# Move the computation of the fp16 low half of the transposed activations from VectorE to GpSimd, with new ordering for the staging buffers

A Trainium2 kernel in raw Bass, reviewed for correctness before it was run.

## The reference

~~~python
import jax, jax.numpy as jnp
from jax import lax
import numpy as np
D_MODEL = 1024
BATCH = 1
SEQ = 2048
DEPTH = 1
DEC_BATCH = 8
DEC_SEQ = 8
PAST_LEN = 16384
PAGE_SIZE = 128
MIX_WIDTH = D_MODEL
CONV_WIDTH = MIX_WIDTH // 2
CONV_GROUPS = 8
CONV_K = 3
M_WIDTH = MIX_WIDTH - CONV_WIDTH
M_HEADS = 4
HEAD_DIM = M_WIDTH // M_HEADS
N_META = 16
CHUNK = 128
EPS = 1e-6
PROJ_SPLITS = [CONV_WIDTH, CONV_WIDTH, CONV_WIDTH, CONV_WIDTH,
               M_WIDTH, M_WIDTH, M_WIDTH, M_WIDTH, M_WIDTH,
               M_HEADS, M_HEADS]
PROJ_WIDTH = sum(PROJ_SPLITS)
kernel_name = 'hymba_conv_mlstm_decode_step'
def rmsnorm(x, g):
    xf = x.astype(jnp.float32)
    y = xf * lax.rsqrt(jnp.mean(xf * xf, axis=-1, keepdims=True) + EPS)
    return (y * g.astype(jnp.float32)).astype(x.dtype)
def short_conv(u, buf, w):
    T = u.shape[1]
    ucat = jnp.concatenate([buf.astype(u.dtype), u], axis=1)
    y = w[0] * ucat[:, 0:T]
    for j in range(1, CONV_K):
        y = y + w[j] * ucat[:, j:j + T]
    return y, ucat[:, -(CONV_K - 1):]
def mlstm_chunk(q, k, v, ig, lf, c_prev, n_prev, m_prev):
    L = q.shape[2]
    b = jnp.cumsum(lf, axis=-1)
    causal = jnp.tril(jnp.ones((L, L), dtype=bool))
    log_d = jnp.where(causal, b[..., :, None] - b[..., None, :] + ig[..., None, :], -jnp.inf)
    m_inter = b + m_prev[..., None]
    m_t = jnp.maximum(m_inter, jnp.max(log_d, axis=-1))
    d = jnp.exp(log_d - m_t[..., None])
    inter = jnp.exp(m_inter - m_t)
    s = jnp.einsum('bhjd,bhsd->bhjs', q, k) * d
    num = jnp.einsum('bhjs,bhsv->bhjv', s, v) + inter[..., None] * jnp.einsum('bhjd,bhdv->bhjv', q, c_prev)
    den = jnp.sum(s, axis=-1) + inter * jnp.einsum('bhjd,bhd->bhj', q, n_prev)
    h = num / jnp.maximum(jnp.abs(den), jnp.exp(-m_t))[..., None]
    m_new = m_t[..., -1]
    w_last = jnp.exp(log_d[..., -1, :] - m_new[..., None])
    decay = inter[..., -1]
    c_new = decay[..., None, None] * c_prev + jnp.einsum('bhs,bhsd,bhsv->bhdv', w_last, k, v)
    n_new = decay[..., None] * n_prev + jnp.einsum('bhs,bhsd->bhd', w_last, k)
    return h, (c_new, n_new, m_new)
def mlstm_seq(q, k, v, ig, lf, state):
    B, H, T, D = q.shape
    nf = T // CHUNK
    hs = []
    if nf > 0:
        def to_chunks(a):
            a = a[:, :, :nf * CHUNK]
            a = a.reshape(a.shape[:2] + (nf, CHUNK) + a.shape[3:])
            return jnp.moveaxis(a, 2, 0)
        def body(carry, xs):
            qc, kc, vc, ic, fc = xs
            h, new = mlstm_chunk(qc, kc, vc, ic, fc, *carry)
            return new, h
        state, hc = lax.scan(body, state, tuple(to_chunks(a) for a in (q, k, v, ig, lf)))
        hs.append(jnp.moveaxis(hc, 0, 2).reshape(B, H, nf * CHUNK, D))
    if T % CHUNK:
        s0 = nf * CHUNK
        h, state = mlstm_chunk(q[:, :, s0:], k[:, :, s0:], v[:, :, s0:], ig[:, :, s0:], lf[:, :, s0:], *state)
        hs.append(h)
    h = hs[0] if len(hs) == 1 else jnp.concatenate(hs, axis=2)
    return h, state
def mixer_layer(x, conv_buf, c0, n0, m0, lead, norm_gain, w_in, conv_w, b_igate, b_fgate, mh_norm_gain, w_out):
    B, T, _ = x.shape
    xn = rmsnorm(x, norm_gain)
    proj = jnp.einsum('btd,dp->btp', xn, w_in)
    gb, gc, hc, zc, q, k, v, o, zm, ig, fg = jnp.split(proj, np.cumsum(PROJ_SPLITS)[:-1].tolist(), axis=-1)
    yc, conv_new = short_conv(gc * hc, conv_buf, conv_w)
    y_conv = gb * yc * jax.nn.silu(zc)
    def heads(a):
        return a.astype(jnp.float32).reshape(B, T, M_HEADS, HEAD_DIM).transpose(0, 2, 1, 3)
    qh, kh, vh = heads(q), heads(k) * (HEAD_DIM ** -0.5), heads(v)
    igh = (ig + b_igate).astype(jnp.float32).transpose(0, 2, 1)
    lfh = jax.nn.log_sigmoid((fg + b_fgate).astype(jnp.float32)).transpose(0, 2, 1)
    state = (c0.astype(jnp.float32), n0.astype(jnp.float32), m0.astype(jnp.float32))
    if lead > 0:
        h_lead, state = mlstm_chunk(qh[:, :, :lead], kh[:, :, :lead], vh[:, :, :lead],
                                    igh[:, :, :lead], lfh[:, :, :lead], *state)
        h_rest, state = mlstm_seq(qh[:, :, lead:], kh[:, :, lead:], vh[:, :, lead:],
                                  igh[:, :, lead:], lfh[:, :, lead:], state)
        h = jnp.concatenate([h_lead, h_rest], axis=2)
    else:
        h, state = mlstm_seq(qh, kh, vh, igh, lfh, state)
    h = h * lax.rsqrt(jnp.mean(h * h, axis=-1, keepdims=True) + EPS)
    h = h.transpose(0, 2, 1, 3).reshape(B, T, M_WIDTH) * mh_norm_gain.astype(jnp.float32)
    y_m = (h.astype(x.dtype) * jax.nn.sigmoid(o)) * jax.nn.silu(zm)
    out = jnp.einsum('btw,wd->btd', jnp.concatenate([y_conv, y_m], axis=-1), w_out)
    c_new, n_new, m_new = state
    return x + out, (conv_new, c_new.astype(x.dtype), n_new.astype(x.dtype), m_new.astype(x.dtype))
def setup_inputs(seed: int = 0) -> dict:
    key = jax.random.key(seed)
    ks = jax.random.split(key, 16)
    f32 = jnp.float32
    return {
        'x_prompt': jax.random.normal(ks[0], (BATCH, SEQ, D_MODEL), f32),
        'x_sample': jax.random.normal(ks[1], (DEC_BATCH, DEC_SEQ, D_MODEL), f32),
        'state_conv': jax.random.normal(ks[2], (DEC_BATCH, CONV_K - 1, CONV_WIDTH), f32),
        'state_mlstm_c': 0.5 * jax.random.normal(ks[3], (DEC_BATCH, M_HEADS, HEAD_DIM, HEAD_DIM), f32),
        'state_mlstm_n': 0.5 * jax.random.normal(ks[4], (DEC_BATCH, M_HEADS, HEAD_DIM), f32),
        'state_mlstm_m': jax.random.normal(ks[5], (DEC_BATCH, M_HEADS), f32),
        'meta_tokens': jax.random.normal(ks[6], (N_META, D_MODEL), f32),
        'norm_gain': 1.0 + 0.05 * jax.random.normal(ks[7], (D_MODEL,), f32),
        'w_in': jax.random.normal(ks[8], (D_MODEL, PROJ_WIDTH), f32) * D_MODEL ** -0.5,
        'conv_w': jax.random.normal(ks[9], (CONV_K, CONV_WIDTH), f32) * CONV_K ** -0.5,
        'b_igate': 0.1 * jax.random.normal(ks[10], (M_HEADS,), f32),
        'b_fgate': jnp.linspace(3.0, 6.0, M_HEADS, dtype=f32) + 0.1 * jax.random.normal(ks[11], (M_HEADS,), f32),
        'mh_norm_gain': 1.0 + 0.05 * jax.random.normal(ks[12], (M_WIDTH,), f32),
        'w_out': jax.random.normal(ks[13], (MIX_WIDTH, D_MODEL), f32) * MIX_WIDTH ** -0.5,
        'final_norm_gain': 1.0 + 0.05 * jax.random.normal(ks[14], (D_MODEL,), f32),
    }
def reference(x_prompt, x_sample, state_conv, state_mlstm_c, state_mlstm_n, state_mlstm_m,
              meta_tokens, norm_gain, w_in, conv_w, b_igate, b_fgate, mh_norm_gain, w_out, final_norm_gain):
    weights = (norm_gain, w_in, conv_w, b_igate, b_fgate, mh_norm_gain, w_out)
    Bp = x_prompt.shape[0]
    meta = jnp.broadcast_to(meta_tokens.astype(x_prompt.dtype)[None], (Bp, N_META, D_MODEL))
    xp = jnp.concatenate([meta, x_prompt], axis=1)
    conv0 = jnp.zeros((Bp, CONV_K - 1, CONV_WIDTH), x_prompt.dtype)
    c0 = jnp.zeros((Bp, M_HEADS, HEAD_DIM, HEAD_DIM), jnp.float32)
    n0 = jnp.zeros((Bp, M_HEADS, HEAD_DIM), jnp.float32)
    m0 = jnp.zeros((Bp, M_HEADS), jnp.float32)
    xs = x_sample
    cs, ns, ms, bs = state_mlstm_c, state_mlstm_n, state_mlstm_m, state_conv
    for _ in range(DEPTH):
        xp, (conv0, c0, n0, m0) = mixer_layer(xp, conv0, c0, n0, m0, N_META, *weights)
        xs, (bs, cs, ns, ms) = mixer_layer(xs, bs, cs, ns, ms, 0, *weights)
    y_prompt = rmsnorm(xp[:, N_META:], final_norm_gain)
    y_sample = rmsnorm(xs, final_norm_gain)
    return (y_prompt, y_sample, conv0, c0, n0, m0, bs, cs, ns, ms)
_drawn_inputs = setup_inputs
def setup_inputs(seed=0):
    import zlib
    import numpy as np
    out = dict(_drawn_inputs(seed))
    spreads = {}
    factors = {'meta_tokens': 2.695, 'mh_norm_gain': 5.424}
    for name, (base, spread) in spreads.items():
        noise = np.random.default_rng([zlib.crc32(name.encode()), seed]).standard_normal(out[name].shape)
        drawn = base * np.exp(spread * noise) if base else spread * noise
        out[name] = __import__('jax').numpy.asarray(drawn.astype(out[name].dtype))
    for name, factor in factors.items():
        out[name] = (out[name] * factor).astype(out[name].dtype)
    return out
~~~

## The kernel before

This version passed the check below.

Parts that the change does not touch are left out, as marked.

~~~python
import concourse.bass as bass
from concourse import mybir
from contextlib import ExitStack
F32 = mybir.dt.float32
F16 = mybir.dt.float16
BF16 = mybir.dt.bfloat16
ALU = mybir.AluOpType
ACT = mybir.ActivationFunctionType
P = 128
D = 1024
KT = D // P
SEQ = 2048
META = 16
DB, DS = 8, 8
MIX = META + DB * DS
H = 4
CW = 512
NB, CH = 4, 4
BT = CH * P
NTOK = MIX + SEQ
EPS = 1e-6
NEG = -1.0e30
WS = 64.0
SK = float(P) ** -0.5
K, V, Q, GC, HC, GB, ZC, O, ZM = range(9)
NT = 9
TILE_COL = {GB: 0, GC: CW, HC: 2 * CW, ZC: 3 * CW, Q: 4 * CW, K: 5 * CW, V: 6 * CW, O: 7 * CW, ZM: 8 * CW}
IG_COL, FG_COL = 9 * CW, 9 * CW + H
GR = 32 + H
A_COL = 40
DV1 = P + 1
STATES_IN = DB * H + DB * 2 * H
STATES_OUT = STATES_IN + 3 * H
PARAMS = KT + 4 * H
STAGES = 3
XBUF = 3
SEGS = [(0, META)] + [(META + DS * i, DS) for i in range(DB)]
SAMPLE_ROUNDS = [(0, 3), (3, 6), (6, 8)]
T0_PRO = 2 + 2 * CH
T1_PRO = 4
X_HALF = {HC: (3,), GB: (5,), ZC: (7,)}
X_END = {V: (0,), Q: (1,), GC: (2,), HC: (4,), GB: (6,)}
X_SQUARE = {K: 0, Q: 1, GC: 2, HC: 3}
SPLIT_AT_HALF = {Q: (4,), GC: (5,), HC: (6,), GB: (7,), ZC: (8,)}
DVE_TURN = 61
ACT_TURN = 37
def t0_uses(b, first):
    names = []
    for t in range(NT):
        names += [("mix", t)] if b == 0 else []
        names += {V: [] if first and b == 0 else ["hT"], Q: ["kT"], GC: ["vT"]}.get(t, [])
        names += [("x", r) for r in X_HALF.get(t, ()) + X_END.get(t, ())] if first else []
    return names
def t1_uses(b, first):
    names = []
    for t in range(NT):
        names += {K: ["mix cols"] if b == 0 else [], Q: ["cols"]}.get(t, []) if first else []
        names += {Q: ["args"], GC: ["kv"], HC: ["score"], GB: ["num"], O: ["hT"]}.get(t, []) if b == 0 else []
        names += [("state", t - V)] if b == 1 and t in (V, Q, GC) else []
        names += {ZC: ["gates"], ZM: ["next cols"] if b == NB - 2 else []}.get(t, []) if first else []
    return names
def ordinal(uses, before, g, b, name, first):
# ... lines 63 to 101 left out
def build(nc, x_prompt, x_sample, state_conv, state_c, state_n, state_m, meta, norm_gain, w_in, conv_w,
# ... lines 103 to 105 left out
    with ctx:
        ctx.enter_context(nc.allow_non_contiguous_dma(reason="small parameters and states"))
        def sb(name, shape, dt=F32):
            return ctx.enter_context(nc.sbuf_tensor(name, shape, dt))
        def sem(name):
            return ctx.enter_context(nc.semaphore(name))
        xTh, xTl = sb("xTh", [P, KT, NTOK], F16), sb("xTl", [P, KT, NTOK], F16)
        Wh, Wl = sb("Wh", [P, NT, KT, P], F16), sb("Wl", [P, NT, KT, P], F16)
        Wg = sb("Wg", [P, KT, 64 + GR], F16)
        mparts = sb("mparts", [64 + H, NTOK], BF16)
        cols = sb("cols", [P, 1 + NB * CH, 5, H])
        decs = sb("decs", [P, DB, H])
        Woh, Wol = xTh[:, :, 0:D], xTl[:, :, 0:D]
        ybuf = [x[:, :, D + META:D + META + BT].rearrange("p k (s t) -> p k s t", s=2) for x in (xTh, xTl)]
        wst = [sb(f"wst{i}", [P, KT, P]) for i in range(STAGES)]
        result = [w[:, :, :].rearrange("p k c -> p (k c)") for w in wst[0:2]]
        wgst = sb("wgst", [P, KT, 2 * H])
        xs = [sb(f"xs{i}", [P, D]) for i in range(XBUF)]
        junk = sb("junk", [P, D], F16)
        xtmp = [sb(f"xtmp{i}", [P, BT]) for i in range(2)]
        fgain = sb("fgain", [P, D])
        ident, ones = sb("ident", [P, P]), sb("ones", [P, P])
# ... lines 128 to 172 left out
        bank = [ctx.enter_context(nc.psum_tensor(f"bank{i}", [P, BT], F32)) for i in range(8)]
        PB, T0, T1, A, S, N = bank[0:2], bank[2], bank[3], bank[4], bank[5], bank[6:8]
        T1_END = t1(H, 0, "args", False) - t1_uses(0, False).index("args")
        OUT = [bank[0:2], bank[4:6]]
# ... lines 177 to 182 left out
        x_sq, x_ms, x_rs, x_scaled = sem("x_sq"), sem("x_ms"), sem("x_rs"), sem("x_scaled")
        x_high, x_low = sem("x_high"), sem("x_low")
        tile_done, p_free = sem("tile_done"), [sem("p0_free"), sem("p1_free")]
        t0_full, t0_free, t1_full, t1_free = sem("t0_full"), sem("t0_free"), sem("t1_full"), sem("t1_free")
# ... lines 187 to 234 left out
        def _(sp):
# ... lines 236 to 245 left out
            def t0_after_x(unit):
                if unit <= CH:
                    return 2 * unit + 2
                b, c = divmod(unit - 1 - CH, CH)
                return t0(0, b, ("x", 2 * c + 1), True) + 1
            load_x(0)
# ... lines 252 to 268 left out
            for t in range(KT):
# ... lines 270 to 273 left out
                sp.dma_start(wst[t % STAGES][:, :, :],
                             w_out[:, t * P:(t + 1) * P].rearrange("(k p) c -> p k c", p=P)).then_inc(w_in_s[t % STAGES], 16)
            def load_y(slot, tok, n):
                for k in range(KT):
                    sp.dma_start(ybuf[slot][:, k, :, 0:n], y_mid[k, :, :, bass.ds(tok, n)]).then_inc(y_in[slot], 16)
            sp.dma_start(fgain[:, :], final_gain.rearrange("(o d) -> o d", o=1).broadcast_to([P, D])).then_inc(fg_in, 16)
            sp.wait_ge(mx_out_c, 16 * H)
# ... lines 281 to 289 left out
                    if c % 2 == 0:
                        slot = 1 - c // 2
                        sp.wait_ge(b_full, j * (2 * CH) + (0 if slot else 2))
                        load_y(slot, j * BT + (MIX + c * P), 2 * P)
                    i = (1 + c) % 2
                    sp.wait_ge(b_out, j * CH + c)
                    sp.dma_start(xs[i][:, :], x_prompt[0, bass.ds(j * BT + c * P, P), :]).then_inc(r_in[i], 16)
        @block.gpsimd
        def _(pool):
            made = [0]
            def step(ins):
                ins.then_inc(pool_step, 1)
                made[0] += 1
                pool.wait_ge(pool_step, made[0])
            pool.memset(biasg[:, :], 0.0).then_inc(bias_clear, 1)
            pool.wait_ge(bias_clear, 1)
            step(pool.memset(ident[:, :], 0.0))
            step(pool.affine_select(out=ident[:, :], in_=ident[:, :], compare_op=ALU.not_equal, fill=1.0, base=0,
                                    pattern=[[-1, P]], channel_multiplier=1))
            step(pool.memset(halves[:, :], -0.5))
            pool.memset(Wg[:, :, :], 0.0).then_inc(const, 1)
            pool.wait_ge(const, 1)
            def x_power(unit):
                n = MIX if unit == 0 else P
                pool.wait_ge(x_sq, unit + 1)
                pool.tensor_scalar(msx[0:n, unit:unit + 1], ssx[0:n, unit:unit + 1], 1.0 / D, EPS, ALU.mult, ALU.add).then_inc(x_ms, 1)
                pool.wait_ge(x_ms, unit + 1)
                pool.tensor_tensor(rsx[0:n, unit:unit + 1], msx[0:n, unit:unit + 1], halves[0:n, 0:1], ALU.pow).then_inc(x_rs, 1)
            x_power(0)
            x_power(1)
            step(pool.memset(ones[:, :], 1.0))
            step(pool.memset(trr, 0.0))
            step(pool.memset(mst[:, :], 0.0))
            for tile, first_of, rest, start in ((restart, chunks(restart[:, :]), 1.0, 0.0), (remix, samples(remix), 1.0, 0.0),
                                               (forget, forget[:, :].rearrange("p (b t) -> p b t", t=DS), 0.0, NEG)):
                step(pool.memset(tile[:, :], rest))
                step(pool.memset(first_of[:, :, 0], start))
            step(pool.memset(rows[0:32, :], 0.0))
            step(pool.memset(rows[32:GR, :], 1.0))
            pool.memset(mparts[:, :], 0.0).then_inc(rows_const, 1)
            pool.wait_ge(rows_const, 1)
            x_power(2)
            step(pool.memset(maskb[:, :], 0.0))
            step(pool.affine_select(out=maskb[:, :], in_=maskb[:, :], compare_op=ALU.is_ge, fill=NEG, base=0,
                                    pattern=[[1, P]], channel_multiplier=-1))
            step(pool.tensor_copy(mixmask[:, :], maskb[0:MIX, 0:MIX]))
            x_power(3)
            step(pool.memset(v1[:, :, P:DV1], 1.0))
            step(pool.memset(um[:, 0:2], 0.0))
            step(pool.memset(v1m[:, P:DV1], 1.0))
            step(pool.memset(rbm[:, :], 0.0))
            x_power(4)
            step(pool.memset(qm[:, :], 0.0))
            for at, n in SEGS[1:]:
                step(pool.affine_select(out=mixmask[:, at:at + n], in_=mixmask[:, at:at + n], compare_op=ALU.is_ge,
                                        fill=NEG, base=-at, pattern=[[0, n]], channel_multiplier=1))
            step(pool.memset(segind[:, :], 1.0))
            step(pool.affine_select(out=segind[:, :], in_=segind[:, :], compare_op=ALU.is_ge, fill=0.0, base=-META,
                                    pattern=[[-DS, DB]], channel_multiplier=1))
            pool.affine_select(out=segind[:, :], in_=segind[:, :], compare_op=ALU.is_ge, fill=0.0, base=META + DS - 1,
                               pattern=[[DS, DB]], channel_multiplier=-1).then_inc(const2, 1)
            pool.wait_ge(const2, 1)
            def store_y(g, b, part):
                done, out = ((yc_low, y_out_c), (ym_low, y_out_m))[part]
                pool.wait_ge(done, nth(g, b) + 1)
                dst = y_mid[bass.ds(g + H * part, 1), :, :, tok0(b):tok0(b) + BT].rearrange("k p s t -> p (k s) t")
                pool.dma_start(dst, yst[:, part, :, :]).then_inc(out, 16)
            def store_mixed(g, part):
                done, out = ((mx_yc_low, mx_out_c), (mx_ym_low, mx_out_m))[part]
                pool.wait_ge(done, g + 1)
                dst = y_mid[bass.ds(g + H * part, 1), :, :, 0:MIX].rearrange("k p s t -> p (k s) t")
                pool.dma_start(dst, ystm[:, part, :, :]).then_inc(out, 16)
            def pool_block(g, b, first):
                if first:
                    x_power(1 + CH * (b + 1))
                if not (first and b == 0):
                    store_y(g if b else g - 1, b - 1 if b else NB - 1, 1)
                if first:
                    for c in range(1, CH):
                        x_power(1 + CH * (b + 1) + c)
                if b == 0:
                    pool.wait_ge(mx_ms, g + 1)
                    pool.tensor_tensor(hm[:, 4:5], hm[:, 3:4], halves[0:MIX, 0:1], ALU.pow).then_inc(mx_rs, 1)
                    store_mixed(g, 0)
                if b == 1:
                    pool.wait_ge(mx_states, g + 1)
                    dst = c_s[:, bass.ds(g, 1), :, :].rearrange("b h d v -> d (b h) v")
                    pool.dma_start(dst, cs[:, :, 0:P]).then_inc(cs_out, 16)
                store_y(g, b, 0)
                pool.wait_ge(h_ms, nth(g, b) + 1)
                pool.tensor_tensor(hrs[:, :], hms[:, :], halves[:, :], ALU.pow).then_inc(h_rs, 1)
                if b == 0:
                    store_mixed(g, 1)
                if b == NB - 1:
                    pool.wait_ge(s_free, nth(g, b) * 3 + 3)
                    pool.dma_start(c_p[0, bass.ds(g, 1), :, :].rearrange("h d v -> d (h v)"), cn[:, 0:P]).then_inc(cn_out, 16)
            for b in range(NB - 1):
                pool_block(0, b, True)
            with pool.Fori(1, H) as g:
                pool_block(g - 1, NB - 1, False)
                for b in range(NB - 1):
                    pool_block(g, b, False)
            pool_block(H - 1, NB - 1, False)
            store_y(H - 1, NB - 1, 1)
            def b_tile(tile, n, c, dst):
                pool.wait_ge(b_ms, tile + 1)
                pool.tensor_tensor(rsx[0:n, c:c + 1], msx[0:n, c:c + 1], halves[0:n, 0:1], ALU.pow).then_inc(b_rs, 1)
                pool.wait_ge(b_out, tile + 1)
                pool.dma_start(dst, result[c % 2][0:n, :]).then_inc(b_store[c % 2], 16)
            pool.wait_ge(finals, 1)
            pool.dma_start(m_p.rearrange("o h -> h o"), mst[:, NB * CH + 1:NB * CH + 2]).then_inc(out_sem, 16)
            pool.dma_start(m_s.rearrange("b h -> h b"), smn[:, :]).then_inc(out_sem, 16)
# ... lines 402 to 417 left out
        def _(pe):
            mm = nc.tensor.matmul
            def split_product(out, wh, wl, k0, k1, tok, n):
                for k in range(k0, k1):
                    xh, xl = xTh[:, k, tok:tok + n], xTl[:, k, tok:tok + n]
                    mm(out, wh[:, k, :], xh, start=(k == 0), stop=False)
                    mm(out, wh[:, k, :], xl, start=False, stop=False)
# ... lines 425 to 430 left out
            def x_round(unit, r, count):
# ... lines 432 to 442 left out
                last.then_inc(t0_full, 1)
            def gates(rounds, tok, n, count):
                pe.wait_ge(x_low, rounds)
                use_t1(count)
                for k in range(KT):
                    if k:
                        mm(T1[0:GR, 0:n], Wg[:, k - 1, 0:GR], xTl[:, k - 1, tok:tok + n], start=False, stop=False)
                    if k == KT - 1:
                        mm(T1[0:GR, 0:n], Wg[:, k, 0:GR], xTl[:, k, tok:tok + n], start=False, stop=False)
                    last = mm(T1[0:64 + GR, 0:n], Wg[:, k, :], xTh[:, k, tok:tok + n], start=(k == 0), stop=(k == KT - 1))
                last.then_inc(t1_full, 1)
            def columns(units, n, count):
# ... lines 455 to 487 left out
            def at_half(g, b, t, first):
# ... lines 489 to 509 left out
                if first:
                    for r in X_HALF.get(t, ()):
                        x_round(1 + CH * (b + 1) + r // 2, r % 2, t0(g, b, ("x", r), first))
            def at_end(g, b, t, first):
                n = nth(g, b)
                if first:
                    for r in X_END.get(t, ()):
                        x_round(1 + CH * (b + 1) + r // 2, r % 2, t0(g, b, ("x", r), first))
                if t == Q:
# ... lines 519 to 645 left out
        def _(act):
# ... lines 647 to 657 left out
            def x_high_part(unit, r, count):
                n, tok = (MIX, 0) if unit == 0 else (P, MIX + (unit - 1) * P)
                i = 2 * unit + r
                act.wait_ge(t0_free, count + 1)
                mark(fn(xTh[:, 4 * r:4 * r + 4, tok:tok + n], xtmp[i % 2][:, 0:4 * n].rearrange("p (k t) -> p k t", k=4),
                   ACT.Copy).then_inc(x_high, 1), x_high, i + 1)
            def gate_logits(unit, n, count):
                act.wait_ge(t1_full, count + 1)
# ... lines 666 to 721 left out
            def at_half(g, b, t, first):
                if first and b == 0:
                    for tile in SPLIT_AT_HALF.get(t, ()):
                        split_w(0, tile)
                if t == V and not (first and b == 0):
# ... lines 727 to 734 left out
                if first:
                    for r in X_HALF.get(t, ()):
                        x_high_part(1 + CH * (b + 1) + r // 2, r % 2, t0(g, b, ("x", r), first))
                    if b == 0 and t == K:
# ... lines 739 to 813 left out
            def x_end(b, t, first):
                for r in X_END.get(t, ()) if first else ():
                    x_high_part(1 + CH * (b + 1) + r // 2, r % 2, t0(0, b, ("x", r), first))
                if first and b == 0 and t == V:
# ... lines 818 to 882 left out
            with act.Fori(1, H) as g:
                order.enter(g)
                act_block(g - 1, NB - 1, False, "weights")
                for b in range(NB - 1):
                    act_block(g, b, False, None)
            order.leave(H - 1)
            act_block(H - 1, NB - 1, False, "output weights")
            heads_high(H, 0, t0(H, 0, "hT", False) - t0_uses(0, False).index("hT"))
            def b_tile(tile, n, i, c):
                act.wait_ge(b_free, tile * 2 + 2)
                mark(fn(junk[0:n, :], xs[i][0:n, :], ACT.Square, accum_out=ssx[0:n, c:c + 1]).then_inc(b_sq, 1), b_sq, tile + 1)
            b_tile(0, DB * DS, 0, 0)
            with act.Fori(0, NB) as j:
                for c in range(CH):
                    b_tile(j * CH + (1 + c), P, (1 + c) % 2, 1 + c)
        @block.vector
        def _(dve):
            order = Order(dve, dve_step, DVE_TURN)
            did, mark = order.did, order.mark
            tt, ts, stt, scan, copy, reciprocal, memset = (order.after(op) for op in (
                nc.vector.tensor_tensor, nc.vector.tensor_scalar, nc.vector.scalar_tensor_tensor,
                nc.vector.tensor_tensor_scan, nc.vector.tensor_copy, nc.vector.reciprocal, nc.vector.memset))
            def pick(out, src):
                return ts(out, src, 1.0, None, ALU.mult)
            def x_scale(unit):
                n, s = (MIX if unit == 0 else P), unit % XBUF
                dve.wait_ge(x_rs, unit + 1)
                mark(ts(xs[s][0:n, :], xs[s][0:n, :], rsx[0:n, unit:unit + 1], None, ALU.mult).then_inc(x_scaled, 1), x_scaled, unit + 1)
            def x_low_part(i):
                unit, r = divmod(i, 2)
                n, tok = (MIX, 0) if unit == 0 else (P, MIX + (unit - 1) * P)
                dve.wait_ge(x_high, i + 1)
                mark(tt(xTl[:, 4 * r:4 * r + 4, tok:tok + n], xtmp[i % 2][:, 0:4 * n].rearrange("p (k t) -> p k t", k=4),
                   xTh[:, 4 * r:4 * r + 4, tok:tok + n], ALU.subtract).then_inc(x_low, 1), x_low, i + 1)
            def x_gain(unit, r, count0):
                n, i = (MIX if unit == 0 else P), 2 * unit + r
                dve.wait_ge(t0_full, count0 + 1)
                mark(tt(xtmp[i % 2][:, 0:4 * n].rearrange("p (k t) -> p k t", k=4), x_bank(count0)[:, 0:4 * n].rearrange("p (k t) -> p k t", k=4),
                   wide(gain[:, 4 * r:4 * r + 4], n), ALU.mult).then_inc(t0_free, 1), t0_free, count0 + 1)
            def gate_abs(unit, n):
                dve.wait_ge(g_logits, unit + 1)
                count = GATE_COUNTS[unit]
                mark(stt(grow[:, 0:n], T1[64:64 + GR, 0:n], 1.0 / WS, grow[:, 0:n], ALU.mult, ALU.add).then_inc(t1_free, 1), t1_free, count + 1)
                f, t = grow[0:H, 0:n], gt[:, 0:n]
                mark(stt(t, f, -1.0, f, ALU.mult, ALU.min).then_inc(g_abs, 1), g_abs, unit + 1)
            def gate_scan(unit, tok, n):
                f, t = grow[0:H, 0:n], gt[:, 0:n]
                a = t if unit else rows[0:H, :]
                dve.wait_ge(g_ln, unit + 1)
                did(stt(lf[:, 0:n], f, 0.0, t, ALU.min, ALU.subtract))
                if unit:
                    did(scan(bcum[:, :], restart[:, :], lf[:, :], 0.0, ALU.mult, ALU.add))
                else:
                    did(scan(bcum[:, 0:MIX], remix[:, :], lf[:, 0:MIX], 0.0, ALU.mult, ALU.add))
                did(copy(t, grow[32:GR, 0:n]))
                did(tt(a, t, bcum[:, 0:n], ALU.subtract))
                for c in range(CH if unit else 1):
                    before, length = CH * (unit - 1) + c + 1 if unit else 0, P if unit else META
                    sl = slice(c * P, c * P + length)
                    did(scan(mrow[:, sl], a[:, sl], a[:, sl], mst[:, before:before + 1], ALU.max, ALU.max))
                    end = c * P + length - 1
                    did(tt(mst[:, before + 1:before + 2], bcum[:, end:end + 1], mrow[:, end:end + 1], ALU.add))
            def gate_turn(unit, tok, n):
                t = gt[:, 0:n]
                a = t if unit else rows[0:H, :]
                ends = (chunks(mrow[:, :])[:, :, P - 1], samples(mrow)[:, :, DS - 1])[unit == 0]
# ... lines 949 to 954 left out
                if unit:
                    k = CH
                    before = mst[:, 1 + CH * (unit - 1):1 + CH * unit]
                    did(copy(arow[:, :], a))
                    did(tt(chunks(trr[32:GR, :]), chunks(a), wide(ends, P), ALU.subtract))
                    did(tt(drl[:, k * H:2 * k * H].rearrange("p (c h) -> p c h", h=H), wide(before, H), each_head(k), ALU.mult))
                else:
                    k, before = DB, sm0[:, :]
                    did(ts(rows[96:96 + H, 0:META], mrow[:, 0:META], -1.0, None, ALU.mult))
                    did(tt(samples(rows[96:96 + H, :]), wide(before, DS), samples(mrow), ALU.subtract))
                    did(ts(trr[32:GR, 0:META], a[:, 0:META], mrow[:, META - 1:META], None, ALU.subtract))
                    did(tt(samples(trr[32:GR, :]), samples(a), wide(ends, DS), ALU.subtract))
                    did(copy(rows[64:64 + H, :], mrow[:, 0:n]))
                did(stt(trr[0:H, 0:n], bcum[:, 0:n], -1.0, mrow[:, 0:n], ALU.mult, ALU.subtract))
                did(tt(rl[:, 0:k], before, ends, ALU.subtract))
                if unit == 0:
                    did(tt(smn[:, :], samples(bcum)[:, :, DS - 1], ends, ALU.add))
                mark(tt(drl[:, 0:k * H].rearrange("p (c h) -> p c h", h=H), wide(rl[:, 0:k], H), each_head(k), ALU.mult)
                     .then_inc(rows_ready, 1), rows_ready, unit + 1)
            def gate_parts(tok):
                block_of, rest = slice(tok, tok + BT), lf[:, :]
                did(copy(mparts[0:H, block_of], mrow[:, :]))
                did(tt(rest, mrow[:, :], mparts[0:H, block_of], ALU.subtract))
                did(copy(mpart[:, :], rest))
                did(copy(mparts[32:GR, block_of], mpart[:, :]))
                did(tt(mparts[64:64 + H, block_of], rest, mpart[:, :], ALU.subtract))
            def each_head(segments):
                return selh[0:H, :].unsqueeze(1).broadcast_to([H, segments, H])
            def split_w(g, t):
                dve.wait_ge(w_high, g * NT + (t + 1))
                mark(stt(Wl[:, t, :, :], wst[t % STAGES][:, :, :], WS, Wh[:, t, :, :], ALU.mult, ALU.subtract).then_inc(w_low, 1), w_low, g * NT + (t + 1))
            def mixed_conv(g):
                conv(ycm[:, 0:META], g, lambda j: um[:, j:j + META])
# ... lines 988 to 1026 left out
            def heads_out(g, b, at):
# ... lines 1028 to 1031 left out
                dve.wait_ge(ym_high, n)
                mark(tt(yst[:, 1, 1, :], dp[:, :], yst[:, 1, 0, :], ALU.subtract).then_inc(ym_low, 1), ym_low, n)
            def update(g, b, c):
                n = nth(g, b)
# ... lines 1036 to 1038 left out
            def at_half(g, b, t, first):
                n = nth(g, b)
                if first and b == 0:
                    for tile in SPLIT_AT_HALF.get(t, ()):
                        split_w(0, tile)
                if t == V and not (first and b == 0):
                    heads_out(g, b, t0(g, b, "hT", first))
                if t == Q:
                    if first:
                        select(g, b, first)
                    dve.wait_ge(t0_full, t0(g, b, "kT", first) + 1)
                    mark(tt(chunks(kw[:, :]), chunks(T0[:, :]), wide(sel[:, :, 1], P), ALU.mult).then_inc(t0_free, 1), t0_free, t0(g, b, "kT", first) + 1)
                if t == GC and b == 0:
                    dve.wait_ge(t1_free, t1(g, b, "args", first) + 1)
                    mark(tt(qdiag, samples(ehm), samples(qfm), ALU.mult).then_inc(mx_q, 1), mx_q, g + 1)
                if t == ZC:
                    if b == 0:
                        dve.wait_ge(cn_meta, g + 1)
                    else:
                        dve.wait_ge(s_free, n * 3)
                    update(g, b, 0)
                if t == O:
                    dve.wait_ge(s_free, n * 3 + 2)
                    update(g, b, 2)
                    if first:
                        gate_scan(b + 2, tok0(b + 1), BT)
                        if b == NB - 2:
                            gate_turn(b + 2, tok0(b + 1), BT)
                if first:
                    for r in X_HALF.get(t, ()):
                        x_gain(1 + CH * (b + 1) + r // 2, r % 2, t0(g, b, ("x", r), first))
                        x_low_part(2 * (1 + CH * (b + 1)) + r)
            def evacuate(g, b, t):
                n = nth(g, b)
                i, left = evacuations(g, b, t)
                src, free = PB[i][:, :], p_free[i]
                if t == HC:
                    if b:
                        did(copy(u[:, 0:2], u[:, BT:BT + 2]))
                    dve.wait_ge(tile_done, n * NT + (t + 1))
                    j, before = evacuations(g, b, GC)
                    dve.wait_ge(p_free[j], before + 1)
                    mark(stt(u[:, 2:], src, 1 / WS, gcs[:, :], ALU.mult, ALU.mult).then_inc(free, 1), free, left + 1)
                    dve.wait_ge(free, left + 1)
                    mark(ts(yc[:, :], u[:, 0:BT], cwt[:, bass.ds(g, 1), 0], None, ALU.mult).then_inc(gc_used, 1), gc_used, n + 1)
                    dve.wait_ge(gc_used, n + 1)
                    did(stt(yc[:, :], u[:, 1:1 + BT], cwt[:, bass.ds(g, 1), 1], yc[:, :], ALU.mult, ALU.add))
                    did(stt(yc[:, :], u[:, 2:2 + BT], cwt[:, bass.ds(g, 1), 2], yc[:, :], ALU.mult, ALU.add))
                    if b == NB - 1:
                        did(pick(cpo[:, bass.ds(g, 1), :].rearrange("p o j -> p (o j)"), u[:, BT:BT + 2]))
                if t == GB:
                    dve.wait_ge(tile_done, n * NT + (t + 1))
                    mark(stt(yc[:, :], src, 1 / WS, yc[:, :], ALU.mult, ALU.mult).then_inc(free, 1), free, left + 1)
                if t == ZC:
                    j, before = evacuations(g, b, GB)
                    dve.wait_ge(p_free[j], before + 1)
                    dve.wait_ge(tanh_zc, n + 1)
                    mark(stt(zs[:, :], tz[:, :], 1.0, src, ALU.add, ALU.mult).then_inc(free, 1), free, left + 1)
                    dve.wait_ge(free, left + 1)
                    mark(stt(yc[:, :], yc[:, :], 0.5 / WS, zs[:, :], ALU.mult, ALU.mult).then_inc(yc_ready, 1), yc_ready, n + 1)
# ... lines 1099 to 1126 left out
            def at_end(g, b, t, first):
# ... lines 1128 to 1137 left out
                if t == ZC:
                    dve.wait_ge(a_free, n * 3 + 2)
                    update(g, b, 1)
                    dve.wait_ge(yc_high, n + 1)
                    mark(tt(yst[:, 0, 1, :], yc[:, :], yst[:, 0, 0, :], ALU.subtract).then_inc(yc_low, 1), yc_low, n + 1)
                if t == O:
                    dve.wait_ge(a_free, n * 3 + 3)
# ... lines 1145 to 1188 left out
            def mixed_end(g, b, t, first):
# ... lines 1190 to 1206 left out
                    did(copy(hm[:, 0:1], T1[0:MIX, P:DV1]))
                    did(stt(hm[:, 0:1], hm[:, 0:1], -1.0, hm[:, 0:1], ALU.mult, ALU.max))
                    did(tt(hm[:, 0:1], hm[:, 0:1], selm[:, 0:1], ALU.max))
                    mark(reciprocal(hm[:, 1:2], hm[:, 0:1]).then_inc(mx_rec, 1), mx_rec, g + 1)
                    dve.wait_ge(mx_sq, g + 1)
                    mark(ts(hm[:, 3:4], hm[:, 2:3], 1.0 / P, EPS, ALU.mult, ALU.add).then_inc(mx_ms, 1), mx_ms, g + 1)
                    dve.wait_ge(mx_rs, g + 1)
                    did(tt(hm[:, 5:6], hm[:, 1:2], hm[:, 4:5], ALU.mult))
                    mark(ts(hnm[:, :], T1[0:MIX, 0:P], hm[:, 5:6], None, ALU.mult).then_inc(t1_free, 1), t1_free, at + 1)
                if t == ZC:
                    dve.wait_ge(mx_yc_high, g + 1)
                    mark(tt(ystm[:, 0, 1, :], ycm[:, :], ystm[:, 0, 0, :], ALU.subtract).then_inc(mx_yc_low, 1), mx_yc_low, g + 1)
                if t == ZM:
                    dve.wait_ge(mx_ym_high, g + 1)
                    mark(tt(ystm[:, 1, 1, :], ymm[:, :], ystm[:, 1, 0, :], ALU.subtract).then_inc(mx_ym_low, 1), mx_ym_low, g + 1)
            def dve_block(g, b, first, following):
                for t in range(NT):
                    if b == 0:
                        mixed_start(g, b, t, first)
                    at_half(g, b, t, first)
                    if first:
                        for r in X_END.get(t, ()):
                            x_gain(1 + CH * (b + 1) + r // 2, r % 2, t0(g, b, ("x", r), first))
                        if b == 0 and t == V:
                            split_w(0, STAGES)
                    if b == 0 and t == HC:
                        mixed_conv(g)
                    evacuate(g, b, t)
                    if first:
                        for r in X_END.get(t, ()):
                            x_low_part(2 * (1 + CH * (b + 1)) + r)
                    at_end(g, b, t, first)
                    if following == "weights":
                        split_w(g + 1, t)
                    if following == "output weights" and t < KT:
                        dve.wait_ge(wo_high, t + 1)
                        mark(stt(Wol[:, :, t * P:(t + 1) * P], wst[t % STAGES][:, :, :], WS, Woh[:, :, t * P:(t + 1) * P],
                            ALU.mult, ALU.subtract).then_inc(wo_low, 1), wo_low, t + 1)
            GATE_COUNTS = [1, 3] + [t1(0, b, "gates", True) for b in range(NB - 1)]
            COLS_COUNTS = ([t1(0, 0, "mix cols", True)] + [t1(0, b, "cols", True) for b in range(NB - 1)] +
                           [t1(0, NB - 2, "next cols", True)])
            dve.wait_ge(const, 1)
            x_scale(0)
            dve.wait_ge(t1_full, 1)
            mark(copy(par[:, STATES_OUT:], T1[:, 0:PARAMS]).then_inc(t1_free, 1), t1_free, 1)
            x_gain(0, 0, 0)
            x_gain(0, 1, 1)
            x_scale(1)
            x_low_part(0)
            x_low_part(1)
            dve.wait_ge(g_high, 1)
            did(stt(Wg[:, :, 64:64 + H], wgst[:, :, H:2 * H], WS, Wg[:, :, 0:H], ALU.mult, ALU.subtract))
            mark(stt(Wg[:, :, 96:96 + H], wgst[:, :, 0:H], WS, Wg[:, :, 32:GR], ALU.mult, ALU.subtract).then_inc(g_low, 1), g_low, 1)
            x_gain(1, 0, 2)
            x_gain(1, 1, 3)
            x_scale(2)
            x_low_part(2)
            x_low_part(3)
            x_gain(2, 0, 4)
            x_gain(2, 1, 5)
            x_scale(3)
            x_low_part(4)
            x_low_part(5)
            x_gain(3, 0, 6)
            x_gain(3, 1, 7)
            x_scale(4)
            dve.wait_ge(rows_const, 1)
            dve.wait_ge(bias_in, 16 * 3)
            gate_abs(0, MIX)
            x_low_part(6)
            x_low_part(7)
            x_gain(4, 0, 8)
            x_gain(4, 1, 9)
            did(memset(selh[:, :], 0.0))
            for q in range(4):
                did(copy(selh[32 * q:32 * q + H, :], ident[32 * q:32 * q + H, 32 * q:32 * q + H]))
            x_low_part(8)
            x_low_part(9)
            dve.wait_ge(t1_full, 3)
            mark(copy(par[:, 0:STATES_IN], T1[:, 0:STATES_IN]).then_inc(t1_free, 1), t1_free, 3)
            split_w(0, 0)
            gate_scan(0, 0, MIX)
            gate_turn(0, 0, MIX)
            split_w(0, 1)
            split_w(0, 2)
            did(copy(identb[:, :], ident[:, :]))
            did(ts(seln[:, :], selh[:, :], -1.0, None, ALU.mult))
            gate_abs(1, BT)
            gate_scan(1, MIX, BT)
            gate_turn(1, MIX, BT)
            for b in range(NB - 1):
                dve_block(0, b, True, None)
            with dve.Fori(1, H) as g:
                order.enter(g)
                dve_block(g - 1, NB - 1, False, "weights")
                for b in range(NB - 1):
                    dve_block(g, b, False, None)
            order.leave(H - 1)
            dve_block(H - 1, NB - 1, False, "output weights")
            heads_out(H, 0, t0(H, 0, "hT", False) - t0_uses(0, False).index("hT"))
            mark(memset(den[:, 0:1], 0.0).then_inc(finals, 1), finals, 1)
            def b_tile(tile, n, i, c, half_count):
                dve.wait_ge(r_in[i], half_count * 16 + 16)
                for h in range(2):
                    dve.wait_ge(b_full, tile * 2 + (h + 1))
                    z = xs[i][0:n, h * BT:(h + 1) * BT]
# ... lines 1313 to 1325 left out
_INS = ['x_prompt', 'x_sample', 'state_conv', 'state_mlstm_c', 'state_mlstm_n', 'state_mlstm_m', 'meta_tokens',
        'norm_gain', 'w_in', 'conv_w', 'b_igate', 'b_fgate', 'mh_norm_gain', 'w_out', 'final_norm_gain']
_OUTS = [(1, SEQ, D), (DB, DS, D), (1, 2, CW), (1, H, P, P), (1, H, P), (1, H),
         (DB, 2, CW), (DB, H, P, P), (DB, H, P), (DB, H)]
def kernel(**inputs):
# ... lines 1331 to 1336 left out
    for name in _INS:
        a = _np.ascontiguousarray(inputs[name])
        arrays[f"in_{name}"] = a
        args.append(nc.dram_tensor(f"in_{name}", a.shape, _mybir.dt.from_np(a.dtype), kind="ExternalInput").ap())
    for i, shape in enumerate(_OUTS):
        args.append(nc.dram_tensor(f"out_{i}", shape, _mybir.dt.float32, kind="ExternalOutput").ap())
    args.append(nc.dram_tensor("y_mid", (KT, P, 2, NTOK), _mybir.dt.float16, kind="Internal").ap())
# ... lines 1344 to 1347 left out
~~~

## The change

The low halves `xTl` of the split activations were subtracted on VectorE, which also carries most of the first pass over the blocks. The change issues those subtractions from GpSimd, interleaved with the `x_power` steps already there. VectorE keeps `x_gain`, which now waits on `x_low` before it refills an `xtmp` buffer. The aim is to shorten VectorE's stream during the prologue and the first three blocks, with the numbers unchanged.

~~~diff
--- before.py
+++ after.py
@@ -314,10 +314,18 @@
                 pool.wait_ge(x_sq, unit + 1)
                 pool.tensor_scalar(msx[0:n, unit:unit + 1], ssx[0:n, unit:unit + 1], 1.0 / D, EPS, ALU.mult, ALU.add).then_inc(x_ms, 1)
                 pool.wait_ge(x_ms, unit + 1)
                 pool.tensor_tensor(rsx[0:n, unit:unit + 1], msx[0:n, unit:unit + 1], halves[0:n, 0:1], ALU.pow).then_inc(x_rs, 1)
+            def x_low_part(i):
+                unit, r = divmod(i, 2)
+                n, tok = (MIX, 0) if unit == 0 else (P, MIX + (unit - 1) * P)
+                pool.wait_ge(x_high, i + 1)
+                pool.tensor_tensor(xTl[:, 4 * r:4 * r + 4, tok:tok + n], xtmp[i % 2][:, 0:4 * n].rearrange("p (k t) -> p k t", k=4),
+                                   xTh[:, 4 * r:4 * r + 4, tok:tok + n], ALU.subtract).then_inc(x_low, 1)
             x_power(0)
             x_power(1)
+            x_low_part(0)
+            x_low_part(1)
             step(pool.memset(ones[:, :], 1.0))
             step(pool.memset(trr, 0.0))
             step(pool.memset(mst[:, :], 0.0))
             for tile, first_of, rest, start in ((restart, chunks(restart[:, :]), 1.0, 0.0), (remix, samples(remix), 1.0, 0.0),
@@ -325,21 +333,27 @@
                 step(pool.memset(tile[:, :], rest))
                 step(pool.memset(first_of[:, :, 0], start))
             step(pool.memset(rows[0:32, :], 0.0))
             step(pool.memset(rows[32:GR, :], 1.0))
+            x_power(2)
+            x_low_part(2)
+            x_low_part(3)
             pool.memset(mparts[:, :], 0.0).then_inc(rows_const, 1)
             pool.wait_ge(rows_const, 1)
-            x_power(2)
             step(pool.memset(maskb[:, :], 0.0))
             step(pool.affine_select(out=maskb[:, :], in_=maskb[:, :], compare_op=ALU.is_ge, fill=NEG, base=0,
                                     pattern=[[1, P]], channel_multiplier=-1))
             step(pool.tensor_copy(mixmask[:, :], maskb[0:MIX, 0:MIX]))
             x_power(3)
+            x_low_part(4)
+            x_low_part(5)
             step(pool.memset(v1[:, :, P:DV1], 1.0))
             step(pool.memset(um[:, 0:2], 0.0))
             step(pool.memset(v1m[:, P:DV1], 1.0))
             step(pool.memset(rbm[:, :], 0.0))
             x_power(4)
+            for i in range(6, 10):
+                x_low_part(i)
             step(pool.memset(qm[:, :], 0.0))
             for at, n in SEGS[1:]:
                 step(pool.affine_select(out=mixmask[:, at:at + n], in_=mixmask[:, at:at + n], compare_op=ALU.is_ge,
                                         fill=NEG, base=-at, pattern=[[0, n]], channel_multiplier=1))
@@ -359,18 +373,26 @@
                 pool.wait_ge(done, g + 1)
                 dst = y_mid[bass.ds(g + H * part, 1), :, :, 0:MIX].rearrange("k p s t -> p (k s) t")
                 pool.dma_start(dst, ystm[:, part, :, :]).then_inc(out, 16)
             def pool_block(g, b, first):
+                unit = 1 + CH * (b + 1)
                 if first:
-                    x_power(1 + CH * (b + 1))
+                    x_power(unit)
                 if not (first and b == 0):
                     store_y(g if b else g - 1, b - 1 if b else NB - 1, 1)
                 if first:
-                    for c in range(1, CH):
-                        x_power(1 + CH * (b + 1) + c)
+                    for halves_, chunk_ in (((0,), 1), ((1,), 2), ((2, 3), 3)):
+                        for r in halves_:
+                            x_low_part(2 * unit + r)
+                        x_power(unit + chunk_)
+                    for r in (4, 5, 6):
+                        x_low_part(2 * unit + r)
                 if b == 0:
                     pool.wait_ge(mx_ms, g + 1)
                     pool.tensor_tensor(hm[:, 4:5], hm[:, 3:4], halves[0:MIX, 0:1], ALU.pow).then_inc(mx_rs, 1)
+                if first:
+                    x_low_part(2 * unit + 7)
+                if b == 0:
                     store_mixed(g, 0)
                 if b == 1:
                     pool.wait_ge(mx_states, g + 1)
                     dst = c_s[:, bass.ds(g, 1), :, :].rearrange("b h d v -> d (b h) v")
@@ -907,17 +929,13 @@
             def x_scale(unit):
                 n, s = (MIX if unit == 0 else P), unit % XBUF
                 dve.wait_ge(x_rs, unit + 1)
                 mark(ts(xs[s][0:n, :], xs[s][0:n, :], rsx[0:n, unit:unit + 1], None, ALU.mult).then_inc(x_scaled, 1), x_scaled, unit + 1)
-            def x_low_part(i):
-                unit, r = divmod(i, 2)
-                n, tok = (MIX, 0) if unit == 0 else (P, MIX + (unit - 1) * P)
-                dve.wait_ge(x_high, i + 1)
-                mark(tt(xTl[:, 4 * r:4 * r + 4, tok:tok + n], xtmp[i % 2][:, 0:4 * n].rearrange("p (k t) -> p k t", k=4),
-                   xTh[:, 4 * r:4 * r + 4, tok:tok + n], ALU.subtract).then_inc(x_low, 1), x_low, i + 1)
             def x_gain(unit, r, count0):
                 n, i = (MIX if unit == 0 else P), 2 * unit + r
                 dve.wait_ge(t0_full, count0 + 1)
+                if i >= 2:
+                    dve.wait_ge(x_low, i - 1)
                 mark(tt(xtmp[i % 2][:, 0:4 * n].rearrange("p (k t) -> p k t", k=4), x_bank(count0)[:, 0:4 * n].rearrange("p (k t) -> p k t", k=4),
                    wide(gain[:, 4 * r:4 * r + 4], n), ALU.mult).then_inc(t0_free, 1), t0_free, count0 + 1)
             def gate_abs(unit, n):
                 dve.wait_ge(g_logits, unit + 1)
@@ -1066,9 +1084,8 @@
                             gate_turn(b + 2, tok0(b + 1), BT)
                 if first:
                     for r in X_HALF.get(t, ()):
                         x_gain(1 + CH * (b + 1) + r // 2, r % 2, t0(g, b, ("x", r), first))
-                        x_low_part(2 * (1 + CH * (b + 1)) + r)
             def evacuate(g, b, t):
                 n = nth(g, b)
                 i, left = evacuations(g, b, t)
                 src, free = PB[i][:, :], p_free[i]
@@ -1231,11 +1248,8 @@
                             split_w(0, STAGES)
                     if b == 0 and t == HC:
                         mixed_conv(g)
                     evacuate(g, b, t)
-                    if first:
-                        for r in X_END.get(t, ()):
-                            x_low_part(2 * (1 + CH * (b + 1)) + r)
                     at_end(g, b, t, first)
                     if following == "weights":
                         split_w(g + 1, t)
                     if following == "output weights" and t < KT:
@@ -1251,38 +1265,28 @@
             mark(copy(par[:, STATES_OUT:], T1[:, 0:PARAMS]).then_inc(t1_free, 1), t1_free, 1)
             x_gain(0, 0, 0)
             x_gain(0, 1, 1)
             x_scale(1)
-            x_low_part(0)
-            x_low_part(1)
             dve.wait_ge(g_high, 1)
             did(stt(Wg[:, :, 64:64 + H], wgst[:, :, H:2 * H], WS, Wg[:, :, 0:H], ALU.mult, ALU.subtract))
             mark(stt(Wg[:, :, 96:96 + H], wgst[:, :, 0:H], WS, Wg[:, :, 32:GR], ALU.mult, ALU.subtract).then_inc(g_low, 1), g_low, 1)
             x_gain(1, 0, 2)
             x_gain(1, 1, 3)
             x_scale(2)
-            x_low_part(2)
-            x_low_part(3)
             x_gain(2, 0, 4)
             x_gain(2, 1, 5)
             x_scale(3)
-            x_low_part(4)
-            x_low_part(5)
             x_gain(3, 0, 6)
             x_gain(3, 1, 7)
             x_scale(4)
             dve.wait_ge(rows_const, 1)
             dve.wait_ge(bias_in, 16 * 3)
             gate_abs(0, MIX)
-            x_low_part(6)
-            x_low_part(7)
             x_gain(4, 0, 8)
             x_gain(4, 1, 9)
             did(memset(selh[:, :], 0.0))
             for q in range(4):
                 did(copy(selh[32 * q:32 * q + H, :], ident[32 * q:32 * q + H, 32 * q:32 * q + H]))
-            x_low_part(8)
-            x_low_part(9)
             dve.wait_ge(t1_full, 3)
             mark(copy(par[:, 0:STATES_IN], T1[:, 0:STATES_IN]).then_inc(t1_free, 1), t1_free, 3)
             split_w(0, 0)
             gate_scan(0, 0, MIX)
~~~

## The check

The check is the build for the chip, then a run in the instruction-level simulator with its race detector on. The run must end, and the outputs must be finite and agree with the reference within bounds. The ways it can end:

A. it passes
B. a data race: two accesses to the same memory (SBUF, PSUM or DRAM) that nothing orders, a PSUM bank conflict among them
C. a semaphore race: a wait that different increments can meet, or an increment or clear that is not ordered with a wait and can change what the wait sees
D. deadlock or hang: instructions wait on each other for ever, whether the build finds the cycle, the simulator stops, or the run times out
E. NaN or inf turns up in an output or on the way
F. wrong values: finite, but they differ from the reference by more than the check allows
G. a read of memory that was never written or still holds another tile's data, or an access out of bounds
H. the build refuses the kernel: no space, an operand or instruction that the hardware rules do not allow, or a check of the builder such as low-precision accumulation
I. the chip stops the program with an error

## The review, before the run

**Staging buffer `xtmp`.** VectorE writes part i in `x_gain`; ScalarE (`x_high_part`) and now GpSimd (`x_low_part`) read it.
- Write to read: `t0_free` leads to ScalarE, ScalarE raises `x_high`, and `pool.wait_ge(x_high, i + 1)` follows.
- Reuse: part i overwrites part i-2. `dve.wait_ge(x_low, i - 1)` is met when parts 0 to i-2 are finished. GpSimd had already waited for ScalarE's read of part i-2, so one wait covers both readers.
- Parts 0 and 1 are first uses and need no wait.

**`xTh` and `xTl`.** GpSimd writes disjoint slices and never rereads them. PE's `gates` does `pe.wait_ge(x_low, rounds)`. The later reuse as `Woh`, `Wol` and `ybuf` must follow PE's reads, so GpSimd's accesses are ordered through PE.

**Counts.** The prologue issues parts 0 to 9. Each first-pass block issues `2 * unit + 0..7` for units 5, 9 and 13, in the order 0, 1, 2, 3, 4, 5, 6, 7. The total is 34 increments in order, as before. All come from one engine's in-order queue, so value i+1 always means part i.

**Prologue deadlock hunt.** GpSimd runs power 1, low 0–1, power 2, low 2–3, power 3, low 4–5, power 4, low 6–9. The old VectorE order was the same with `x_scale` in place of power, so no `x_rs` gains a dependency that VectorE did not already have.
- `rows_const` now comes after `x_power(2)` and low 3. VectorE waits for it only after `x_scale(4)`, which is later.
- `x_scale(2)` no longer implies `rows_const`. VectorE writes only `xs`, `par`, `xtmp` and `Wg` before its explicit wait.
- `const2` now follows low 9. An early wait for either semaphore in the unshown ScalarE or PE prologue would be the danger.

**Block deadlock hunt.** Rounds 0 to 7 occur at V end, Q end, GC end, HC half, HC end, GB half, GB end and ZC half.
- Round 2's gain needs low 0. GpSimd first passes `x_power(unit)` and `store_y(..., 1)`. The latter needs `ym_low` from `heads_out` at V half, which is earlier.
- Rounds 3 and 4 need low 1 and low 2, behind powers `unit+1` and `unit+2`. Their squares come at Q and GC.
- Round 6 needs low 4, behind power `unit+3`, whose square is at HC. Round 6 transposes that unit and needed the power already.
- `x_scale` does not appear in `at_half` or `dve_block`. If it sits in `at_end`, power `unit+3` needs only rounds up to HC half, which are earlier.
- In block 0, `mx_rs` now follows low 6. The old VectorE waited for `x_high` of round 6 before `at_end(GB)`, so ScalarE cannot depend on that stage first.
- Low 7 correctly comes after the `mx_rs` pow. Placed before it, GpSimd would wait on the ZC-half gain while VectorE waited on `mx_rs`.
- `gates` needs all eight lows. Low 7 precedes the `mx_states`, `yc_low` and `h_ms` waits, so no cycle forms.

**VectorE bookkeeping.** The removed operations were `mark`ed, not `did`, and ran only in the prologue or with `first` true. `DVE_TURN = 61` and the loop's step counts are therefore untouched. The next operation after a half-tile `x_gain` now follows its `t0_free` mark, a pattern already used for `X_END`.

**Operands.** All three tensors are in SBUF, so GpSimd may touch them; the Trainium skill's GPSIMD Engine Reference bars only PSUM. Shapes match at [P, 4, 128] and [P, 4, 80]. The dtypes are fp32 minus fp16 into fp16, as before, with the same arithmetic. The name `halves_` avoids shadowing the `halves` tensor.

**Least trust.** The moved `rows_const` and the interleaving around `mx_rs` deserve the least trust, since parts of ScalarE and PE are unseen. Next is the pair of back-to-back `x_low` increments on GpSimd with no completion wait between them. That is safe if the detector takes one engine's increments as ordered, as PE's successive `t0_full` increments appear to require.

Chances: A 82%, B 4%, C 4%, D 6%, E 0.5%, F 1%, G 1%, H 1%, I 0.5%.

Forecast: A.

## The result

The version passed the check.

## Which parts matter

Each of these was run through the same check:

- the change without its part at lines 368 to 916 (from `for c in range(1, CH):`) of the kernel before: deadlocked ("DeadlockException: Deadlock detected! / simulate(): machine quiescent with 43 timeline(s) still parked — deadlock: /   core 0 I-1030: parked on DeviceAcquire { device: Engine { engine: PE, component: WAIT_STAGE }, role: OTHER, parts: DeviceParts { mask: 65535, mode: 0 } }")

## Why

**Producer counts.** GpSimd issues parts 0 to 9 in its prologue and `2 * unit + 0..7` in each of the three `first` blocks, which is 10 + 24 = 34 increments of `x_low`. They come from one queue in index order, so the value i + 1 means that part i is finished.

The run with a part left out decides that the block producers are needed. That part replaces the loop `for c in range(1, CH):` in `pool_block` with the interleaved `x_low_part` calls, and it also deletes VectorE's own `x_low_part`. VectorE's calls are removed by other parts, so without this one nothing issues parts 10 and up, and `x_low` stops at 10.

In code order, block 0 then goes as follows:
- The gain at V end is i = 10 and needs 9, which is met.
- The gain at Q end is i = 11 and needs 10, which is met.
- The gain at GC end is i = 12 and needs 11. VectorE waits at `dve.wait_ge(x_low, i - 1)`, and GpSimd has no later instruction that raises the semaphore.

The tool reports a deadlock with 43 timelines still parked; the one it prints, I-1030, is parked on acquiring PE's wait stage. The message names no semaphore, so the stop at i = 12 is worked out from the code and not printed.

**Reuse of `xtmp`.** Part i overwrites the buffer of part i - 2. `dve.wait_ge(x_low, i - 1)` means that parts 0 to i - 2 have been subtracted. GpSimd passed `pool.wait_ge(x_high, i + 1)` before each subtraction, so ScalarE's read of that part was finished as well. In the earlier version VectorE's own waits on its marks covered this, and moving the reader to another engine made the new wait necessary. A wait one lower would let the gain write while part i - 2 was still being read; not run.

**Order around `mx_rs`.** In block 0 GpSimd runs low 4, 5 and 6, then the `ALU.pow` that raises `mx_rs`, then low 7. Round 6 is in `X_END[GB]`, and its gain is issued before `at_end` for GB. Round 7 is in `X_HALF[ZC]`. VectorE reaches `dve.wait_ge(mx_rs, g + 1)` in `mixed_end`, in a branch written ahead of the ZC one. If that branch is reached before the round 7 gain, low 7 placed ahead of the pow would make GpSimd wait for a part that VectorE could only start after `mx_rs`. That placement was not run.

**Powers between the lows.** The gain of round 2 needs low 0, round 3 needs low 1 behind `x_power(unit + 1)`, and round 4 needs low 2 behind `x_power(unit + 2)`. `X_SQUARE` puts those squares at Q and GC, before the gains at HC. Low 4 to 6 stand behind `x_power(unit + 3)`, whose square is at HC, before round 6 at GB end.

**Prologue.** `rows_const` now comes after low 2 and 3. Those need the gains of unit 1, which VectorE issues before `dve.wait_ge(rows_const, 1)`. The passing run shows that no other engine needs `rows_const` or `const2` too early.

**Values.** The subtraction has the same operands, dtypes and ALU operation as before, and `gates` still waits on `x_low`.

**Not settled.** The only run with a part left out removes the block producers. No run isolates the `x_gain` wait, the place of low 7 or the moved `rows_const`.

## On a chip

The pass does not show that the change saves time: the Trainium skill's GPSIMD Engine Reference gives about 2.6 cycles per element for a two-input elementwise operation on GpSimd, and says its SBUF interfaces are shared with VectorE. That page also warns that consecutive Pool instructions do not order the eight cores, but by the code each subtraction reads only what VectorE and ScalarE wrote and waits on `x_high`. Nothing shown tests the rounding of the mixed fp32 and fp16 subtraction into fp16 on silicon.

## The review in hindsight

The forecast of A was right. Two steps decided it. The first was the count of 34 increments in index order from one engine. The second was reading `dve.wait_ge(x_low, i - 1)` as finishing part i - 2 for both readers of `xtmp`.

The block hunt matched the gains of rounds 2, 3, 4 and 6 against the low part each needs and the power in front of it. The run with a part left out bears on the presence of those low parts, not on their places among the powers: with no block producers, the gain i = 12 has nothing to meet its wait. The remark that low 7 must follow the `mx_rs` pow is sound if the `mx_rs` branch of `mixed_end` runs before the round 7 gain, but it was not run. The doubt about back-to-back `x_low` increments with no wait between them was closed by the pass, since the race detector raised nothing. No real flaw shows.

## What to carry to other kernels

When a reader of a double buffer moves to another engine, look for the wait that replaces the old engine's own waits, and check that its value covers the last use of that same slot and every reader of it. Then count the increments on the new engine over every block. The run above shows that a consumer's wait without the moved producer ends in a deadlock once the increments already issued are used up. Place each moved instruction in the new engine's queue against the waits already there, since an in-order queue holds back everything behind a wait.
